# A change to a kernel

A Trainium2 kernel in Tile for eight cores. Each change is traced through the code before it is run; then its result is given, and at the end why.

## The inputs

From the reference program:

~~~python
D_MODEL = 1024
BATCH = 1
SEQ = 512
DEPTH = 2
CTX_LEN = 256
GRID_W = 64
D_MIX = D_MODEL
D_S5 = D_MIX // 2
D_LRU = D_MIX - D_S5
S5_GROUP_CH = 16
S5_GROUPS = D_S5 // S5_GROUP_CH
S5_STATE = 64
LRU_HEADS = 8
LRU_HEAD_DIM = D_LRU // LRU_HEADS
LRU_CONV = 4
LRU_PAD = (2, 1)
LRU_C = 8.0
D_FF = 2816
FFN_CONV = 3
N_DIR = 2
N_MOD = 6
LN_EPS = 1e-6
DEEPNORM_ALPHA = (2 * DEPTH) ** 0.25
DEEPNORM_BETA = (8 * DEPTH) ** -0.25
kernel_name = "hybrid_s5_rglru_convffn_deepnorm_dit"
~~~

The reference program's inputs, by name, type and shape, before any split over the cores:

~~~text
x: bfloat16 [1, 512, 1024]
c: bfloat16 [1, 1024]
ctx: bfloat16 [1, 256, 1024]
c_ctx: bfloat16 [1024]
w_mod: bfloat16 [2, 1024, 6144]
b_mod: bfloat16 [2, 6144]
w_in: bfloat16 [2, 1024, 1536]
s5_lam_re: bfloat16 [2, 2, 32, 64]
s5_lam_im: bfloat16 [2, 2, 32, 64]
s5_log_dt: bfloat16 [2, 2, 32]
s5_b_re: bfloat16 [2, 2, 32, 64, 16]
s5_b_im: bfloat16 [2, 2, 32, 64, 16]
s5_c_re: bfloat16 [2, 2, 32, 16, 64]
s5_c_im: bfloat16 [2, 2, 32, 16, 64]
s5_d: bfloat16 [2, 512]
s5_w_glu: bfloat16 [2, 512, 512]
s5_b_glu: bfloat16 [2, 512]
lru_conv_w: bfloat16 [2, 4, 512]
lru_conv_b: bfloat16 [2, 512]
lru_w_a: bfloat16 [2, 2, 8, 64, 64]
lru_b_a: bfloat16 [2, 2, 512]
lru_w_x: bfloat16 [2, 2, 8, 64, 64]
lru_b_x: bfloat16 [2, 2, 512]
lru_lam: bfloat16 [2, 2, 512]
w_out: bfloat16 [2, 1024, 1024]
ln1_g: bfloat16 [2, 1024]
ln1_b: bfloat16 [2, 1024]
ffn_w_up: bfloat16 [2, 1024, 5632]
ffn_conv_w: bfloat16 [2, 3, 3, 2816]
ffn_conv_b: bfloat16 [2, 2816]
ffn_w_down: bfloat16 [2, 2816, 1024]
ln2_g: bfloat16 [2, 1024]
ln2_b: bfloat16 [2, 1024]
~~~

## The kernel

This version passes the check below. Parts that the changes do not touch are left out, as marked.

~~~python
import math
import numpy as np
import concourse.bass as bass
from concourse import mybir
AF = mybir.ActivationFunctionType
ALU = mybir.AluOpType
f32 = mybir.dt.float32
bf = mybir.dt.bfloat16
i32 = mybir.dt.int32
MUL, ADD, SUB = ALU.mult, ALU.add, ALU.subtract
ALPHA = 4.0 ** 0.25
EPS = 1e-6
TWO_PI = 2.0 * math.pi
G8 = [list(range(8))]
NTX, NTC, NT = 64, 32, 96
def input_shard_spec():
    S = ("core_a", "core_b", "hbm")
    return {
        "x": (None, S, None), "ctx": (None, S, None),
        "w_mod": (None, None, S), "b_mod": (None, S),
        "s5_lam_re": (None, None, S, None), "s5_lam_im": (None, None, S, None),
        "s5_log_dt": (None, None, S),
# ... lines 23 to 28 left out
        "ffn_conv_w": (None, None, None, S), "ffn_conv_b": (None, S),
    }
def kernel(tc, ins, outs):
    with tc.sbuf_pool(name="const", bufs=1) as cp, tc.sbuf_pool(name="work", bufs=1) as wp, \
            tc.psum_pool(name="ps", bufs=8) as pp:
        Kern(tc, ins, outs, cp, wp, pp).run()
OWN = (0, 2, 8)
class Kern:
    def __init__(self, tc, ins, outs, cp, wp, pp):
        self.tc, self.nc, self.ins, self.outs = tc, tc.nc, ins, outs
        self.cp, self.wp, self.pp = cp, wp, pp
        self.L = ins["w_in"].shape[0]
    def bank(self, shape, dt=f32, name="pb"):
        return self.pp.tile(shape, dt, name=name, tag="b")
    def tmp(self, shape, dt=f32, name="tmp", tag=None, bufs=None):
        if tag is None:
            n = int(np.prod(shape[1:]))
            tag, bufs = ("w3", 4) if dt in (f32, i32) and n > 384 else ("w1", 9)
        return self.wp.tile(shape, dt, name=name, tag=tag, bufs=bufs)
    def exchange(self, out_ap, in_ap, **kw):
        with self.tc.collective(replica_groups=G8, shared_outs=[out_ap], sems=1) as cc:
            (recv,) = cc.sems
            cc.remote_dma_broadcast_einops(out_ap, in_ap, remote_sem=recv, **kw)
            cc.wait_inc(recv, 16, acquire=[out_ap])
    def pump(self, n=10000):
        while n > 0 and self.bg:
            try:
                if next(self.bg[0]) == "tail":
                    return
                n -= 1
            except StopIteration:
                self.bg.pop(0)
    def step(self, gen, n):
        for _ in range(n):
            next(gen, None)
    def gate(self, tile_ap, src_ap):
        self.nc.gpsimd.tensor_copy(tile_ap, src_ap)
    def run(self):
        E = mybir.EngineType
        with self.tc.manual_schedule(engines={E.PE, E.Activation, E.DVE, E.Pool}):
            self.body()
    def body(self):
        L = self.L
        self.bg, self.AV, self.Af, self.wj = [], {}, {}, {}
        self.filler = 0
        self.KS = ((0, 4), (4, 8))
        self.zeros()
        self.load_first()
# ... lines 77 to 117 left out
        for l in range(L):
# ... lines 119 to 123 left out
            self.close_stage(l, nt2, 2, "up")
            if not last:
                self.bg = [self.s5_prep(l + 1)]
            self.ffn(l, nt2)
            self.down(l, nt2)
            if not last:
                self.close_stage(l, nt2, 5, "in")
                self.vectors(l + 1, 3)
            nt = nt2
        self.finish()
    def keep(self, out, n):
        for _ in range(n):
            self.nc.tensor.matmul(out, self.identb, self.ib[:, 0:out.shape[-1]], start=True, stop=True, skip_group_check=True)
    def zeros(self):
        nc, cp = self.nc, self.cp
        self.R1 = cp.tile([128, 8, 9, 32], bf, name="R1")
        self.R2 = cp.tile([128, 8, 9, 32], bf, name="R2")
        self.bp = cp.tile([128, 8, 32], bf, name="bpad")
        self.A1 = cp.tile([128, 4, 8, 32], bf, name="A1p")
        self.XL = cp.tile([128, 774], bf, name="XL")
        self.up = cp.tile([128, 3, 10, 66], bf, name="upad")
        self.upc = cp.tile([128, 3, 258], bf, name="upadc")
        self.rm = cp.tile([32, 128], bf, name="rowM")
        self.rowL = cp.tile([32, 128], bf, name="rowL")
        self.rowB = cp.tile([128, 128], bf, name="rowB")
        for t in (self.rm, self.rowL, self.rowB, self.A1, self.bp):
            nc.vector.memset(t[:], 0.0)
    def rows_to_cols(self, rows, n, cols):
        p = self.bank([128, n], bf, "ptr")
        self.nc.tensor.transpose(p[:], rows[0:n, :], self.identb[0:n, 0:n])
        self.nc.vector.tensor_copy(cols[:, 0:n], p[:])
    def load_first(self):
        nc, ins, cp, L = self.nc, self.ins, self.cp, self.L
# ... lines 157 to 163 left out
        ib = cp.tile([128, 256], bf, name="identb")
# ... lines 165 to 170 left out
        wm = cp.tile([128, L, 8, 768], bf, name="wmod", tag="big2")
        self.wmod = [wm[:, l] for l in range(L)]
        self.xrow = self.wp.tile([96, 1024], bf, name="xrow", tag="PB", bufs=1)
# ... lines 174 to 177 left out
        self.rlam = cp.tile([L, 128], bf, name="rowlam")
        nc.scalar.dma_start(out=self.rlam[:].rearrange("l (d p) -> l d p", d=2), in_=ins["lru_lam"][:, :, :])
        self.colM = cp.tile([128, 32], f32, name="colM")
        self.rows_to_cols(rm, 32, self.colM)
        self.onesf = cp.tile([128, 96], f32, name="onesf")
        nc.vector.memset(self.onesf[:], 1.0 / 1024.0)
        self.ones_c = cp.tile([128, 1], bf, name="ones_c")
# ... lines 185 to 188 left out
        self.sel4 = cp.tile([4, 2, 128], bf, name="sel4")
        self.s4t = s4t
        self.beta = cp.tile([96, 16], bf, name="beta")
        nc.vector.memset(self.beta[:], 0.0)
        self.ones1 = cp.tile([1, 128], bf, name="ones1")
        nc.vector.memset(self.ones1[:], 1.0)
        self.junk = cp.tile([128, 1], f32, name="junk")
        self.half1 = cp.tile([128, 96], bf, name="half1")[64:65]
        nc.vector.memset(self.half1, 0.5)
        self.win, self.wup, self.wdown = {}, {}, {}
    def load_mod(self, l):
        src = self.ins["w_mod"][l].rearrange("(k p) n -> p k n", p=128)
        for k in range(0, 8, 4):
            self.nc.sync.dma_start(out=self.wmod[l][:, k:k + 4, :], in_=src[:, k:k + 4, :])
    def load_s5(self):
        nc, ins, cp, L = self.nc, self.ins, self.cp, self.L
# ... lines 205 to 215 left out
        self.rs = rs = cp.tile([32, 128], bf, name="rowS")
        for i, nm in enumerate(("s5_lam_re", "s5_lam_im")):
            nc.gpsimd.dma_start(out=rs[8 * L * i:8 * L * (i + 1), :].rearrange("r (h p) -> r h p", h=2),
                                in_=ins[nm][:, :, :, :].rearrange("l d g p -> (l d g) p").unsqueeze(1).to_broadcast([8 * L, 2, 64]))
        self.logdt = cp.tile([1, 8 * L], bf, name="logdt")
        nc.gpsimd.dma_start(out=self.logdt[:], in_=ins["s5_log_dt"][:, :, :].rearrange("l d g -> (l d g)").unsqueeze(0))
        self.crow = cp.tile([128, self.n_row], f32, name="crow")
# ... lines 223 to 225 left out
        A = self.rowL
# ... lines 227 to 245 left out
        self.swap = cp.tile([128, 128], bf, name="swap")
        nc.sync.dma_start(out=self.swap[:], in_=swt[:, :])
        self.B1 = cp.tile([128, 8 * L, 16], bf, name="B1")
        for i, nm in enumerate(("s5_b_re", "s5_b_im")):
            nc.sync.dma_start(out=self.B1[64 * i:64 * i + 64], in_=ins[nm][:, :, :, :, :].rearrange("l d g p c -> p (l d g) c"))
        self.crows = cp.tile([128, L, 2, 64], bf, name="crows")
        for i, nm in enumerate(("s5_c_re", "s5_c_im")):
            nc.sync.dma_start(out=self.crows[:, :, i, :], in_=ins[nm][:, :, :, :, :].rearrange("l d g c p -> (d g c) l p"))
        self.idf = idf
        self.colS = cp.tile([128, 32], f32, name="colS")
        self.sgn = cp.tile([128, 2], f32, name="sgn")
# ... lines 257 to 260 left out
        self.sgs = cp.tile([128, 1], f32, name="sgs")
        nc.vector.memset(self.sgs[0:64], 1.0 - 2e-5)
        nc.vector.memset(self.sgs[64:128], 2e-5 - 1.0)
        self.halfpi = cp.tile([128, 1], f32, name="halfpi")
        nc.vector.memset(self.halfpi[:], math.pi / 2)
        self.one_c = cp.tile([128, 1], f32, name="one_c")
        nc.vector.memset(self.one_c[:], 1.0)
    def load_lru(self):
        nc, ins, cp, L = self.nc, self.ins, self.cp, self.L
        self.colA = cp.tile([128, 32], f32, name="colA")
        self.WA = cp.tile([128, L, 128], bf, name="WA")
        self.WX = cp.tile([128, L, 128], bf, name="WX")
        for t, nm in ((self.WA, "lru_w_a"), (self.WX, "lru_w_x")):
            nc.gpsimd.memset(t[:], 0.0)
            for d in range(2):
                nc.sync.dma_start(out=t[64 * d:64 * d + 64, :, 64 * d:64 * d + 64],
                                  in_=ins[nm][:, d, 0, :, :].rearrange("l i j -> i l j"))
    def load_rows(self, gate):
        nc, ins, cp, L = self.nc, self.ins, self.cp, self.L
        nc.sync.dma_start(out=self.sel4[:].rearrange("p a b -> p (a b)"), in_=self.s4t[:, :])
        B = self.rowB
# ... lines 282 to 302 left out
        self.colB = cp.tile([128, 128], f32, name="colB")
    def load_late(self):
        gate = self.PB[0:1, 0:1]
        for l in range(1, self.L):
            self.gate(self.wmod[l][0:1, 0:5:4, 0:1], gate.unsqueeze(2).to_broadcast([1, 2, 1]))
            self.load_mod(l)
        self.load_up(0, gate)
        self.load_layer(0, gate)
    def load_win(self, l, gate=None):
        nc, cp = self.nc, self.cp
        t = cp.tile([128, 8, 256], bf, name="win", tag="win")
        if gate is not None:
            self.gate(t[0:1, 0, 0:256:64], gate.to_broadcast([1, 4]))
        src = self.ins["w_in"][l].rearrange("(k p) n -> p k n", p=128)
        for j, base in enumerate((0, 1024, 512, 512)):
            nc.sync.dma_start(out=t[:, :, 64 * j:64 * j + 64], in_=src[:, :, bass.ds(self.pid * 64 + base, 64)])
        self.win[l] = t
    def load_layer(self, l, gate):
        nc, cp, ins = self.nc, self.cp, self.ins
        wog = cp.tile([128, 8, 1536], bf, name="wog", tag="big1")
# ... lines 323 to 335 left out
    def load_up(self, l, gate):
        nc, cp, ins = self.nc, self.cp, self.ins
        wu = cp.tile([128, 8, 704], bf, name="wup", tag="wup")
        for j in range(2):
            self.gate(wu[0:1, 0, 352 * j:352 * j + 1], gate)
        src = ins["ffn_w_up"][l].rearrange("(k p) n -> p k n", p=128)
        for j, base in enumerate((0, 2816)):
            nc.sync.dma_start(out=wu[:, :, 352 * j:352 * j + 352], in_=src[:, :, bass.ds(self.pid * 352 + base, 352)])
        self.wupt = wu
    def load_down(self, l, half, gate):
        nc, cp, ins = self.nc, self.cp, self.ins
        wd = cp.tile([128, 8, 3, 512], bf, name="wdown", tag=f"big{half + 1}")
        if gate is not None:
            self.gate(wd[0:1, 0, :, 0:1], gate.unsqueeze(2).to_broadcast([1, 3, 1]))
        src = ins["ffn_w_down"][l].rearrange("(r f) n -> f r n", f=352)[:, :, 512 * half:512 * half + 512]
        for m in range(3):
            mm = 128 if m < 2 else 96
            nc.sync.dma_start(out=wd[0:mm, :, m, :], in_=src[128 * m:128 * m + mm])
        self.wdown[half] = wd
    def silu(self):
        nc, cp, L = self.nc, self.cp, self.L
        th = cp.tile([128, 16], f32, name="sil_t")
        nc.scalar.activation(th[:], self.colM[:, 0:16], AF.Tanh, scale=0.5)
        s1 = cp.tile([128, 16], f32, name="sil_s")
        nc.vector.scalar_tensor_tensor(out=s1[:], in0=th[:], scalar=1.0, in1=self.colM[:, 0:16], op0=ADD, op1=MUL)
        self.sil = cp.tile([128, 8, 2], bf, name="sil")
        nc.vector.tensor_scalar(out=self.sil[:].rearrange("p k j -> p j k"), in0=s1[:].rearrange("p (j k) -> p j k", j=2),
                                scalar1=0.5, scalar2=None, op0=MUL)
        self.mods = cp.tile([128, L, 12], f32, name="mods")
        self.MOD = cp.tile([128, L, 96], f32, name="MOD")
    def mod(self, l):
        nc, cp, L = self.nc, self.cp, self.L
        p = self.bank([128, 6, 2], f32, "pmod")
        for i in range(6):
            for k in range(8):
                nc.tensor.matmul(p[:, i, :], self.wmod[l][:, k, 128 * i:128 * i + 128], self.sil[:, k, :],
                                 start=(k == 0), stop=(k == 7))
        b = 16 + 6 * l
        nc.vector.tensor_tensor(out=self.mods[:, l, :].rearrange("p (i j) -> p i j", j=2), in0=p[:],
                                in1=self.colM[:, b:b + 6].unsqueeze(2).to_broadcast([128, 6, 2]), op=ADD)
        self.exchange(self.MOD[:, l, :].rearrange("p (r f) -> p r f", r=8), self.mods[:, l, :], repeat="R p f -> S p R f")
    def modv(self, l, q):
        return self.MOD[:, l, 16 * q:16 * q + 16].rearrange("p (k j) -> p k j", j=2)
    def ln_consts(self):
        nc, cp, L = self.nc, self.cp, self.L
        V, n = nc.vector, 8 * L
        self.rows_to_cols(self.rowB, 128, self.colB)
        ln = self.colB[:, 0:4 * n].rearrange("p (n t m) -> p n t m", n=2, t=2)
        g, b = ln[:, :, 0, :], ln[:, :, 1, :]
        self.GV = GV = cp.tile([128, 2, n, 5], f32, name="GV")
        V.tensor_copy(GV[:, :, :, 0], g)
        V.tensor_copy(GV[:, :, :, 3], b)
    def ln_means(self):
        nc, cp, L = self.nc, self.cp, self.L
# ... lines 390 to 396 left out
        SV = cp.tile([128, 2 * n, 2, 6], bf, name="SV")
# ... lines 398 to 405 left out
        self.KC = cp.tile([96, 2 * L, 5], f32, name="KC")
# ... lines 407 to 410 left out
        self.AG = cp.tile([128, 2, 2, n], f32, name="AGB")
        V.tensor_scalar(out=self.AG[:], in0=ln, scalar1=ALPHA, scalar2=None, op0=MUL)
    def vectors(self, l, q):
        nc, cp, L = self.nc, self.cp, self.L
        V = nc.vector
        key = "in" if q == 0 else "up"
        AV = cp.tile([128, 8, 2, 4], bf, name="AV" + key, tag="AV" + key, bufs=1)
        Af = cp.tile([128, 8, 2], f32, name="Af" + key, tag="Af" + key, bufs=1)
# ... lines 419 to 432 left out
    def corrections(self, key, l):
        nc, cp = self.nc, self.cp
        W, n = (self.win[l], 256) if key == "in" else (self.wupt, 704)
        step = 256 if key == "in" else 352
        wj = cp.tile([8, n], bf, name="wj" + key, tag="wj" + key, bufs=1)
        ps = []
# ... lines 439 to 445 left out
        def copies():
            for a, p in ps:
                nc.scalar.copy(wj[:, a:a + step], p)
        return copies
    def segs(self, nt):
        return ((0, 0, NTX),) if nt <= NTX else ((0, 0, NTX), (1, NTX, nt))
    def send(self, parts, nt, rows_fn, first=None, between=None):
        cp, wp = self.cp, self.wp
        self.H = [wp.tile([128, 8, b - a, nt], bf, name=f"H{h}", tag=f"H{h}", bufs=1) for h, (a, b) in enumerate(self.KS)]
        self.Rw = wp.tile([16, 8, nt], bf, name="Rw", tag="Rw", bufs=1)
        Hf = [h[:].rearrange("p r k n -> p r (k n)") for h in self.H]
        with self.tc.collective(replica_groups=G8, shared_outs=[Hf[0], Hf[1], self.Rw[:]], sems=3) as cc:
            def rows(rw):
                cc.remote_dma_broadcast_einops(self.Rw[:], rw[:], remote_sem=cc.sems[2], repeat="R p f -> S p R f")
                cc.wait_inc(cc.sems[2], 16, acquire=[self.Rw[:]])
# ... lines 461 to 469 left out
    def token_scales(self, nt):
        self.PB = self.wp.tile([128, 768], f32, name="PB", tag="PB", bufs=1)
        self.rhs_rows = [self.Rw[0:8, :, a:b] for j, a, b in self.segs(nt)]
        for j, a, b in self.segs(nt):
            n = 8 * (b - a)
            p = self.bank([128, n], f32, "pPB")
            self.nc.tensor.matmul(p[:].rearrange("p (r n) -> p r n", r=8), self.selP, self.Rw[:, :, a:b], start=True, stop=True)
            self.nc.scalar.copy(self.PB[:, 512 * j:512 * j + n], p[:])
    def squares(self, t, h, nt):
        nc = self.nc
        s = slice(*self.KS[h])
        nc.scalar.copy(self.tb[:, s, :], t[:, s, 0:nt])
        nc.scalar.activation(self.sq[:, s, :], t[:, s, 0:nt], AF.Square)
    def col1(self, nm, n=1, dt=f32):
        return self.wp.tile([96, n], dt, name=nm, tag="c_" + nm, bufs=1)
    def std(self, D, nt, out, meanwhile=None):
        V = self.nc.vector
        ve, R = self.col1("ve"), self.wp.tile([96, 1], f32, name="rstd", tag="c_rstd", bufs=4)
        V.tensor_scalar(out=ve[0:nt], in0=D, scalar1=0.0, scalar2=EPS, op0=ALU.min, op1=SUB)
        self.nc.scalar.activation(out, ve[0:nt], AF.Sqrt, scale=-1.0)
        if meanwhile is not None:
            meanwhile()
        V.reciprocal(R[0:nt], out)
        return R[0:nt]
    def moments(self, nt, ln):
        nc = self.nc
        V = nc.vector
# ... lines 497 to 507 left out
        S = self.col1("S", 6)[0:nt]
# ... lines 509 to 513 left out
    def token_rows(self, nt, ln, between=None, before=None):
        nc = self.nc
        V = nc.vector
        if before is not None:
            before()
        S = self.moments(nt, ln)
        M = S[:, 0:1]
        D = self.col1("D", 2)[0:nt]
        b4 = self.col1("b4", 4)[0:nt]
        if ln is None:
            V.scalar_tensor_tensor(out=D[:, 0:1], in0=M, scalar=M, in1=S[:, 4:5], op0=MUL, op1=SUB)
            P = self.std(D[:, 0:1], nt, b4[:, 3:4])
            V.tensor_scalar(out=b4[:, 0:1], in0=M, scalar1=-1.0, scalar2=None, op0=MUL)
            V.memset(b4[:, 1:3], 0.0)
        else:
# ... lines 529 to 533 left out
            def centered():
                V.scalar_tensor_tensor(out=nC, in0=kc[:, 0:3], scalar=M, in1=S[:, 1:4], op0=MUL, op1=SUB)
                V.tensor_scalar(out=b4[:, 0:1], in0=M, scalar1=-1.0, scalar2=None, op0=MUL)
                V.scalar_tensor_tensor(out=w3, in0=nC[:, 1:2], scalar=M, in1=D[:, 1:2], op0=MUL, op1=SUB)
            def shifted():
                V.tensor_tensor(out=b4[:, 2:3], in0=nM2, in1=s, op=MUL)
            R = self.std(D[:, 0:1], nt, s, centered)
# ... lines 541 to 546 left out
            P = self.col1("P")[0:nt]
# ... lines 548 to 550 left out
        be = self.beta
# ... lines 552 to 559 left out
        rw = self.wp.tile([16, nt], bf, name="rows", tag="rows", bufs=1)
        V.tensor_copy(rw[:], pr[:])
        return rw
    def new_squares(self, nt):
        self.tb = self.wp.tile([128, 8, nt], bf, name="tb16", tag="w1", bufs=9)
        self.sq = self.wp.tile([128, 8, nt], bf, name="sq16", tag="sq16", bufs=1)
    def scaled(self, t, h, nt, key):
        nc = self.nc
        n = self.KS[h][1] - self.KS[h][0]
        hs = self.wp.tile([128, n, nt], bf, name="hs", tag="hs", bufs=2)
        s = slice(*self.KS[h])
        for j, a, b in self.segs(nt):
            nc.vector.tensor_tensor(out=hs[:, :, a:b], in0=t[:, s, a:b],
                                    in1=self.Af[key][:, s, j:j + 1].to_broadcast([128, n, b - a]), op=MUL)
        return hs
    def open_stage(self, nt):
        def rows():
            self.step(self.common, 3)
            self.step(self.prep, 3)
            self.step(self.common, 3)
            for h in range(2):
                self.squares(self.x0, h, nt)
            self.load_rows(self.H[0][0:1, 0, 0, 0:1])
            self.lru_common()
            self.step(self.prep, 1)
            self.filler = 12
            return self.token_rows(nt, None, begin)
        def begin():
            self.warm(AF.Sin)
            self.corrections("in", 0)()
            self.in_half(0, 0)
            self.step(self.prep, 2)
        self.send(lambda h: self.scaled(self.x0, h, nt, "in"), nt, rows)
    def warm(self, func):
        self.nc.scalar.activation(self.junk[:], self.one_c[:], func)
    def residual(self, l, nt, gq, h, t):
        nc = self.nc
        s = slice(*self.KS[h])
        G = self.modv(l, gq)
        for j, a, b in self.segs(nt):
            nc.vector.tensor_tensor(out=t[:, s, a:b], in0=self.mix[h][:, :, a:b],
                                    in1=G[:, s, j:j + 1].to_broadcast([128, self.KS[h][1] - self.KS[h][0], b - a]), op=MUL)
        nc.vector.tensor_tensor(out=t[:, s, :], in0=t[:, s, :], in1=self.XA[:, s, 0:nt], op=ADD)
    def close_stage(self, l, nt, gq, key):
        nc = self.nc
        V = nc.vector
# ... lines 606 to 609 left out
        def part(h):
            self.residual(l, nt, gq, h, t)
            hs = self.scaled(t, h, nt, key)
            self.squares(t, h, nt)
            return hs
# ... lines 615 to 624 left out
        M, R = self.M_R
        loc = self.wp.tile([96, 4], bf, name="loc", tag="loc", bufs=1)[0:nt]
# ... lines 627 to 642 left out
        XA = self.wp.tile([128, 8, nt], f32, name="XA", tag="XA", bufs=2)
        self.XA = XA
        def broadcast_a():
            pl = self.bank([4, nt], f32, "ploc")
            nc.tensor.matmul(pl[:], loc, self.identb[0:nt, 0:nt], start=True, stop=True)
            lr = self.wp.tile([4, nt], bf, name="locr", tag="locr", bufs=1)
            V.tensor_copy(lr[:], pl[:])
            self.lr = lr
        def broadcast_b():
# ... lines 652 to 655 left out
            rm = self.wp.tile([128, 2, nt], f32, name="rm", tag="rm", bufs=1)
# ... lines 657 to 665 left out
    def reduce_angle(self, x, n, cp, name, two=False):
        nc = self.nc
        ni = self.tmp([128, n], i32, name + "i") if n > 100 else cp.tile([128, n], i32, name=name + "i", tag=f"ri{n}", bufs=1)
        nc.vector.tensor_scalar(out=ni[:], in0=x, scalar1=1.0 / TWO_PI, scalar2=None, op0=MUL)
        c1 = float(np.float32(6.28125)) if two else float(np.float32(TWO_PI))
        c2 = TWO_PI - 6.28125
        r = self.tmp([128, n], f32, name + "r") if n > 100 else cp.tile([128, n], f32, name=name + "r", tag=f"rr{n}", bufs=2)
        nc.vector.scalar_tensor_tensor(out=r[:], in0=ni[:], scalar=-c1, in1=x, op0=MUL, op1=ADD)
        if two:
            nc.vector.scalar_tensor_tensor(out=r[:], in0=ni[:], scalar=-c2, in1=r[:], op0=MUL, op1=ADD)
        return r
    def sincos(self, r, n, s_out, c_out, name, scale=1.0 - 2e-5):
        nc = self.nc
        a = self.tmp([128, n], f32, name + "a")
        nc.scalar.activation(s_out, r[:], AF.Sin, scale=scale)
        nc.scalar.activation(a[:], r[:], AF.Abs)
        cosine = lambda out: nc.scalar.activation(out, a[:], AF.Sin, scale=-1.0, bias=self.halfpi[:])
        if c_out is None:
            return cosine
        cosine(c_out)
    def s5_common(self):
        nc, cp, wp, L = self.nc, self.cp, self.wp, self.L
# ... lines 688 to 692 left out
        T = lambda nm: cp.tile([128, n], f32, name="s5" + nm)
        V, TT = nc.vector, nc.vector.tensor_tensor
# ... lines 695 to 700 left out
        self.PR = cp.tile([128, n, 17], f32, name="PR")
        self.PI = cp.tile([128, n, 17], f32, name="PI")
# ... lines 703 to 705 left out
        def powers(dst, base):
            TT(out=dst[:].rearrange("p (l d g e) -> p l d g e", l=L, d=2, g=4)[:, :, d],
               in0=base[:].rearrange("p (l d g) -> p l d g", l=L, d=2)[:, :, d].unsqueeze(3).to_broadcast([128, L, 4, 17]),
               in1=self.eidx[:, d, :].unsqueeze(1).unsqueeze(1).to_broadcast([128, L, 4, 17]), op=MUL)
# ... lines 710 to 743 left out
        G = nc.gpsimd
        GT = G.tensor_tensor
# ... lines 746 to 773 left out
        self.b1 = cp.tile([128, n, 16], f32, name="b1t")
        self.b2 = cp.tile([128, n, 16], f32, name="b2t")
        self.c1 = cp.tile([128, n, 16], f32, name="c1t")
        self.c2 = cp.tile([128, n, 16], f32, name="c2t")
        yield
        yield from self.s5_layer(0)
    def s5_layer(self, l):
        nc = self.nc
        V, TT = nc.vector, nc.vector.tensor_tensor
# ... lines 783 to 804 left out
    def s5_prep(self, l):
        nc, cp, wp = self.nc, self.cp, self.wp
        o = 8 * l
        R1, R2, bp = self.R1, self.R2, self.bp
        def grp(t3, g2):
            return t3.rearrange("p (a b) c -> p a b c", b=2)[:, :, g2]
        def cmul(eng, dst, a, n, ne, eo, g2, x, y, op):
            pick = lambda t: grp(t[:, o + a:o + a + n], g2)
            P = lambda t: pick(t)[:, :, eo:eo + ne].unsqueeze(3).to_broadcast([128, n // 2, ne, 16])
            Q = lambda t: pick(t).unsqueeze(2).to_broadcast([128, n // 2, ne, 16])
            tag, bufs = ("cm", 2) if eng is nc.gpsimd else ("w1", 9)
            ta = self.tmp([128, n // 2, ne, 16], f32, "ta", tag=tag, bufs=bufs)
            tb = self.tmp([128, n // 2, ne, 16], f32, "tb", tag=tag, bufs=bufs)
            eng.tensor_tensor(out=ta[:], in0=P(self.PR), in1=Q(x), op=MUL)
            eng.tensor_tensor(out=tb[:], in0=P(self.PI), in1=Q(y), op=MUL)
            out = dst.rearrange("p (a b) e c -> p a b e c", b=2)[:, :, g2, :, 16 * g2:16 * g2 + 16]
            return lambda: eng.tensor_tensor(out=out, in0=ta[:], in1=tb[:], op=op)
        def series(todo):
            last = None
            for args in todo:
                add = cmul(*args)
                if args[0] is nc.gpsimd:
                    add()
                    add = None
                if last is not None:
                    last()
                last = add
                yield
            if last is not None:
                last()
        def turned(eng):
            for a, b in ((0, 64), (64, 0)):
                eng.tensor_copy(R2[a:a + 64], R1[b:b + 64])
        def r_products(eng, R, x, y, op):
            return series([(eng, R[:, a:a + 4], a, 4, 9, 8, g2, x, y, op) for g2 in range(2) for a in (0, 4)])
        COS = cp.tile([128, 2, 4, 97], f32, name="COS", tag="COS")
        SIN = cp.tile([128, 2, 4, 97], f32, name="SIN", tag="SIN")
        A8 = cp.tile([128, 2, 4, 97], f32, name="A8", tag="A8")
# ... lines 843 to 867 left out
        LS1 = cp.tile([128, 8, 2, 128], bf, name="LS1", tag="LS1")
        LS2 = cp.tile([128, 8, 2, 128], bf, name="LS2", tag="LS2")
        A1 = self.A1
        def a_products(q):
            return series([(nc.vector, A1[:], 4 * q, 4, 8, 0, g2, self.b1, self.b2, ADD) for g2 in range(2)])
        def state_weights(q):
            p = self.bank([128, 8, 128], bf, "pls")
            for j in range(8):
                dg, h = j // 2, j % 2
                nc.tensor.transpose(p[:, j, :], A1[:, dg, 4 * h:4 * h + 4, :].rearrange("p a b -> p (a b)"), self.identb[:])
            v = lambda t: t[:, 4 * q:4 * q + 4].rearrange("p a h m -> p (a h) m")
            def second():
                halves = lambda t: t.rearrange("p a (h c) -> p a h c", h=2)
                nc.scalar.copy(halves(v(LS2))[:, :, ::-1, :], halves(p[:]))
            def firsts(copy=nc.scalar.copy):
                copy(v(LS1), p[:])
            return firsts, second
        TO = cp.tile([128, 2, 2, 256], bf, name="TO", tag="TO")
        self.s5 = dict(LS1=LS1, LS2=LS2, R1=R1, R2=R2, TO=TO, COS=COS, SIN=SIN, A8=A8)
        def response(pr_):
            p = self.bank([128, 2, 256], f32, "pto")
            for tau in range(8):
                hp, t4 = tau // 4, tau % 4
                first = True
                for d in range(2):
                    for g2 in range(2):
# ... lines 894 to 900 left out
                        nc.tensor.matmul(out, bp[:, dg, :], rhs.rearrange("p a b -> p (a b)"),
                                         start=(first and hp == 0), stop=True, skip_group_check=True)
                        first = False
            for hp in range(2):
                nc.tensor.matmul(p[:, hp, 128 * hp:128 * hp + 128], self.identb, self.Dd[:, pr_, :],
                                 start=False, stop=True, skip_group_check=True)
            return lambda: nc.scalar.copy(TO[:, pr_], p[:])
        def blocks():
            for g2 in range(2):
                nc.vector.tensor_copy(grp(bp[:], g2)[:, :, 16 * g2:16 * g2 + 16], grp(self.b1[:, o:o + 8, :], g2))
# ... lines 911 to 957 left out
    def skip_diag(self, l):
        self.Dd = self.cp.tile([128, 2, 128], bf, name="Dd", tag="Dd")
        for q in range(2):
            D = self.acol["D"] + 2 * l + q
            if l:
                self.nc.scalar.activation(self.Dd[:, q, :], self.identb, AF.Identity, scale=self.colA[:, D:D + 1])
            else:
                self.nc.vector.tensor_scalar(out=self.Dd[:, q, :], in0=self.identb, scalar1=self.colA[:, D:D + 1],
                                             scalar2=None, op0=MUL)
    def lru_decay(self):
        nc, cp, L = self.nc, self.cp, self.L
        lam_c = cp.tile([128, L], f32, name="lrulam")
        self.rows_to_cols(self.rlam, L, lam_c)
        lam = lam_c[:]
        T = lambda nm: cp.tile([128, L], f32, name="lru" + nm)
# ... lines 973 to 978 left out
        def rest():
            nc.gpsimd.tensor_tensor(out=sp[:], in0=rl[:], in1=ln[:], op=ADD)
            nc.gpsimd.tensor_scalar(out=self.sp4[:], in0=sp[:], scalar1=4.0, scalar2=None, op0=MUL)
            nc.gpsimd.tensor_scalar(out=self.sm4[:], in0=sp[:], scalar1=-4.0, scalar2=None, op0=MUL)
        self.lru_rest = rest
    def lru_common(self):
        nc, cp, L = self.nc, self.cp, self.L
        self.lru_rest()
        a = self.acol
        T = lambda nm: cp.tile([128, L], f32, name="lru" + nm)
        self.hba, self.hbx = T("hba"), T("hbx")
        for dst, nm in ((self.hba, "lru_b_a"), (self.hbx, "lru_b_x")):
            nc.gpsimd.tensor_scalar(out=dst[:], in0=self.colA[:, a[nm]:a[nm] + L], scalar1=0.5, scalar2=None, op0=MUL)
        self.cdiag = cp.tile([128, 4 * L, 128], bf, name="cdiag")
        for q in range(4 * L):
            c = a["cw"] + q
            nc.scalar.activation(self.cdiag[:, q, :], self.identb, AF.Identity, scale=self.colA[:, c:c + 1])
    def ffn_prep(self, l, eng, ms=(0, 1, 2)):
        nc, cp, b, L = self.nc, self.cp, self.bcol, self.L
        if 0 in ms:
            self.fd = cp.tile([128, 9, 3, 128], bf, name="fdiag", tag="fdiag")
            self.fb = []
        for m in ms:
            for t in range(9):
                c = b["fw"] + 9 * L * m + l * 9 + t if m < 2 else b["fw2"] + l * 9 + t
                if eng is nc.scalar:
                    eng.activation(self.fd[:, t, m, :], self.identb, AF.Identity, scale=self.colB[:, c:c + 1])
                else:
                    eng.tensor_scalar(out=self.fd[:, t, m, :], in0=self.identb, scalar1=self.colB[:, c:c + 1],
                                      scalar2=None, op0=MUL)
            c = b["fb"] + L * m + l if m < 2 else b["fb2"] + l
            self.fb.append(self.colB[:, c:c + 1])
    def x_in(self):
        nc = self.nc
        p = self.bank([128, 8, 96], bf, "pxt")
        for k in range(8):
            nc.tensor.transpose(p[:, k, :], self.xrow[:, 128 * k:128 * k + 128], self.identb[0:96, 0:96])
        self.x0 = self.tmp([128, 8, 96], bf, "x0")
        nc.vector.tensor_copy(self.x0[:], p[:])
        self.XA = self.wp.tile([128, 8, 96], f32, name="XA", tag="XA", bufs=2)
        def affine():
            nc.gpsimd.tensor_scalar(out=self.XA[:], in0=self.x0[:], scalar1=ALPHA, scalar2=None, op0=MUL)
        self.broadcast = (lambda: None), affine
    def in_half(self, l, h, pieces=(0, 1, 2, 3)):
        nc, W = self.nc, self.win[l]
        if h == 0 and 0 in pieces:
            self.pin = [[self.bank([128, 512], f32, f"px{m}"), self.bank([128, 256], f32, f"pc{m}")] for m in range(2)]
        for i, (m, (j, a, b)) in enumerate((m, seg) for m in (1, 0) for seg in self.segs(NT)):
            if i in pieces:
                o = self.pin[m][j][:].rearrange("p (r n) -> p r n", r=8)
                for k in range(self.KS[h][1] - self.KS[h][0]):
                    nc.tensor.matmul(o, W[:, self.KS[h][0] + k, 128 * m:128 * m + 128], self.H[h][:, :, k, a:b],
                                     start=(h == 0 and k == 0), stop=False, skip_group_check=True)
    def in_close(self, l):
        self.in_rows(l, (0, 1))
        for i in (2, 3):
            self.in_half(l, 1, (i,))
            self.in_rows(l, (i,))
    def in_rows(self, l, pieces=(0, 1, 2, 3)):
        wj = self.wj["in"]
        for i, (m, (j, a, b)) in enumerate((m, seg) for m in (1, 0) for seg in self.segs(NT)):
            if i in pieces:
                self.nc.tensor.matmul(self.pin[m][j][:].rearrange("p (r n) -> p r n", r=8), wj[:, 128 * m:128 * m + 128],
                                      self.rhs_rows[j], start=False, stop=True, skip_group_check=True)
    def inproj(self, l, nt):
        nc, ps = self.nc, self.pin
        XL, PB = self.XL, self.PB
        self.ug = self.tmp([128, 768], bf, "ug")
        V = nc.vector
# ... lines 1048 to 1055 left out
    def mixers(self, l, last):
        nc = self.nc
        ug, XL = self.ug, self.XL
        V, ACT, G, PE = nc.vector, nc.scalar, nc.gpsimd, nc.tensor
        s5 = self.s5
        COS, SIN, A8 = s5["COS"], s5["SIN"], s5["A8"]
        tmp = self.tmp
# ... lines 1063 to 1067 left out
        U = self.wp.tile([128, 2, 192], bf, name="U", tag="U")
        for i, (pr, t) in enumerate((pr, t) for pr in range(2) for t in range(4)):
            d, src = U[32 * t:32 * t + 32, pr, :], ug[32 * pr:32 * pr + 32, t::4]
            (G if l and i % 2 else V).tensor_copy(d, src)
        if l == 0:
            weights = s5["weights"](1)
            weights[0](V.tensor_copy)
        XC = tmp([128, 768], bf, "XC")
# ... lines 1076 to 1079 left out
        mz = self.wp.tile([128, 3, 4, 97], f32, name="mz", tag="mz", bufs=1)
        Z = [mz[:, 0], mz[:, 1]]
        IX = [mz[:, 2], tmp([128, 4, 97], f32, "IX1", tag="IX1", bufs=1)[:]]
        V.memset(Z[0][:, :, 0:1], 0.0)
        V.memset(Z[1][:, :, 96:97], 0.0)
        CG = tmp([128, 2, 4, 97], bf, "CG")
        SG = tmp([128, 2, 4, 97], bf, "SG")
# ... lines 1087 to 1103 left out
        def gates(Wt, dst, hb):
            for a, n in ((256, 512), (0, 256)):
                pg = self.bank([128, n], f32, "pg")
                PE.matmul(pg[:], Wt[:, l, :], XC[:, a:a + n], start=True, stop=True)
                ACT.activation(dst[:, a:a + n], pg[:], AF.Tanh, scale=0.5, bias=hb[:, l:l + 1])
        fl = lambda t: t.rearrange("p g q -> p (g q)")
        def rotate(d, between=None):
            step = slice(None, None, 1 if d == 0 else -1)
            V.tensor_tensor_scan(fl(IX[d])[:, step], fl(A8[:, d])[:, step], fl(Z[d])[:, step], 0.0, MUL, ADD)
            if between is not None:
                between()
            G.tensor_tensor(out=CG[:, d], in0=IX[d], in1=COS[:, d], op=MUL)
            V.tensor_tensor(out=SG[:, d], in0=IX[d], in1=SIN[:, d], op=MUL)
# ... lines 1117 to 1137 left out
        def drive():
            V.scalar_tensor_tensor(out=a2[:], in0=a2[:], scalar=1.0, in1=tq[:], op0=ADD, op1=MUL)
            ACT.activation(tq[:], a2[:], AF.Sqrt, scale=0.25)
            self.warm(AF.Gelu_apprx_tanh)
# ... lines 1142 to 1148 left out
        HS = tmp([128, 768], bf, "HS")
# ... lines 1150 to 1152 left out
        py = self.bank([128, 2, 2, 96], f32, "py")
        mm = [[], [], []]
        for pr in range(2):
            for h in range(2):
                for hp in range(2):
                    mm[1].append((pr, h, s5["TO"][:, pr, hp, 128 * h:128 * h + 128], U[:, pr, hp::2], 0, 96))
                for d in range(2):
                    for R, X in ((s5["R2"], SG), (s5["R1"], CG)):
# ... lines 1161 to 1169 left out
        mm = mm[0] + mm[1] + mm[2]
        for i, (pr, h, w, x, a, b) in enumerate(mm):
            PE.matmul(py[:, pr, h, a:b], w, x, start=(i == 0), stop=(i == len(mm) - 1), skip_group_check=True)
        gg = tmp([128, 768], bf, "gg")
# ... lines 1174 to 1176 left out
        ACT.activation(gy[:, :, :, 0:8], pv[:, :, 32:96].rearrange("p q (s j) -> p q s j", s=8), AF.Gelu_apprx_tanh)
        if not last:
            ACT.activation(gy[:, :, :, 8:12], pv[:, :, 0:32].rearrange("p q (s j) -> p q s j", s=8), AF.Gelu_apprx_tanh)
        nt = NTX if last else NT
        Y = self.wp.tile([128, 8, NT], bf, name="Ymix", tag="Ymix")
        HL = tmp([128, 768], bf, "HL")
# ... lines 1183 to 1185 left out
        V.tensor_tensor(out=Y[64:128, :, 0:NTX], in0=hv(HL, 256, 768), in1=hv(gg, 256, 768), op=MUL)
        if not last:
            V.tensor_tensor(out=Y[64:128, :, NTX:NT], in0=hv(HL, 0, 256), in1=hv(gg, 0, 256), op=MUL)
        for i, (pr, h, t) in enumerate((pr, h, t) for pr in range(2) for h in range(2) for t in range(4)):
            d, src = Y[32 * pr:32 * pr + 32, :, 4 * h + t:nt:8], gy[32 * t:32 * t + 32, 2 * pr + h, :, 0:nt // 8]
            if i in (0, 3, 6, 9, 12, 14):
# ... lines 1192 to 1194 left out
        self.Yr = self.wp.tile([128, 8, nt], bf, name="Yr", tag="Yr")
# ... lines 1196 to 1205 left out
    def glu_out(self, l, nt):
# ... lines 1207 to 1219 left out
        Yg = self.tmp([128, 8, nt], bf, "Yg")
        nc.vector.tensor_copy(Yg[64:128], Yr[64:128])
        for q in range(2):
            c = slice(4 * q, 4 * q + 4)
            nc.vector.scalar_tensor_tensor(out=Yg[0:64, c], in0=th[:, c], scalar=1.0, in1=Yr[0:64, c], op0=ADD, op1=MUL)
        self.mix = []
        self.KS = ((0, 3), (3, 8))
        for q in range(2):
            n = self.KS[q][1] - self.KS[q][0]
            p = self.bank([128, n, nt], f32, "pmix")
            for c in ((0, 1, 2, 3), (4, 5, 6, 7)):
                for k in range(n):
                    o = self.KS[q][0] + k
                    for r in c:
                        nc.tensor.matmul(p[:, k, :], self.wout[:, r, 128 * o:128 * o + 128], Yg[:, r, :],
                                         start=(k == 0 and r == 0), stop=(k == n - 1 and r == 7), skip_group_check=True)
            self.mix.append(p)
    def up_begin(self, m, nt):
        segs = self.segs(nt)
        self.up_m, self.up_nt = m, nt
        self.pup = [[self.bank([128, 8, b - a], f32, f"{nm}{j}") for j, a, b in segs] for nm in ("pu", "pv")]
        self.up_half(0, (0, 1))
    def up_half(self, h, which):
        for w in which:
            for j, a, b in self.segs(self.up_nt):
                self.up_mm(0, w, self.pup[w][j], j, a, b, (h,))
    def up_close(self, w):
        for j, a, b in self.segs(self.up_nt):
            self.up_mm(0, w, self.pup[w][j], j, a, b, (), close=True)
    def up_rest(self, i):
        if i:
            self.up_close(0)
        self.up_half(1, (i,))
        if i:
            self.up_close(1)
    def up_early(self, i):
        (j, a, b), = self.segs(self.up_nt)
        k0, k1 = self.KS[1]
        ks = (range(k0, k0 + 2), range(k0 + 2, k1))[i]
        if i:
            self.up_mm(0, 0, self.pup[0][j], j, a, b, (), close=True)
        for k in ks:
            self.nc.tensor.matmul(self.pup[1][j][0:128], self.wupt[:, k, 352:480], self.H[1][:, :, k - k0, a:b],
                                  start=False, stop=False, skip_group_check=True)
        if i:
            self.up_mm(0, 1, self.pup[1][j], j, a, b, (), close=True)
    def up_mm(self, m, w, p, j, a, b, halves, rs=slice(0, 8), close=False):
        M = 128 if m < 2 else 96
        c = slice(352 * w + 128 * m, 352 * w + 128 * m + M)
        for h in halves:
            for k in range(self.KS[h][1] - self.KS[h][0]):
                self.nc.tensor.matmul(p[0:M, rs], self.wupt[:, self.KS[h][0] + k, c], self.H[h][:, rs, k, a:b],
                                      start=(h == 0 and k == 0), stop=False, skip_group_check=True)
        if close:
            self.nc.tensor.matmul(p[0:M, rs], self.wj["up"][:, c], self.rhs_rows[j][:, rs], start=False, stop=True,
                                  skip_group_check=True)
    def ffn(self, l, nt):
        nc = self.nc
        V, PE = nc.vector, nc.tensor
        act = self.wp.tile([128, 8, 3, nt], bf, name="actt", tag="mz", bufs=1)
# ... lines 1280 to 1284 left out
        PB = self.PB
        PBv = [PB[:, 0:512].rearrange("p (r n) -> p r n", r=8), PB[:, 512:768].rearrange("p (r n) -> p r n", r=8)]
        R = lambda m: 128 if m < 2 else 96
        def project(m, w):
            ps = []
            for j, a, b in segs:
                p = self.bank([128, 8, b - a], f32, ("pu", "pv")[w] + str(j))
                self.up_mm(m, w, p, j, a, b, (0, 1), close=True)
                ps.append(p)
            return ps
        def put_u(m, ps):
            M = R(m)
            for j, a, b in segs:
                o = self.up[0:M, m, 1:9, 1:65] if j == 0 else self.upc[0:M, m, 1:257].rearrange("p (r n) -> p r n", r=8)
                V.tensor_tensor(out=o, in0=ps[j][0:M], in1=PBv[j][0:M], op=MUL)
        def put_v(m, ps):
            M, out = R(m), []
            for j, a, b in segs:
                v = self.tmp([128, 8, b - a], bf, "vx", tag=f"v{j}", bufs=2)
                V.tensor_tensor(out=v[0:M], in0=ps[j][0:M], in1=PBv[j][0:M], op=MUL)
                out.append(v)
            return out
        def column(m, t):
            b, L = self.bcol, self.L
            c = b["fw"] + 9 * L * m + l * 9 + t if m < 2 else b["fw2"] + l * 9 + t
            return self.colB[0:R(m), c:c + 1]
        def tap(m, t):
            di, dj = t // 3, t % 3
            return self.up[0:R(m), m, di:di + 8, dj:dj + 64]
        def some_taps(m):
            acc = self.tmp([128, 8, 64], f32, "acc")[0:R(m)]
            for i, t in enumerate(OWN):
                if i == 0:
                    V.tensor_scalar(out=acc, in0=tap(m, t), scalar1=column(m, t), scalar2=None, op0=MUL)
                else:
                    V.scalar_tensor_tensor(out=acc, in0=tap(m, t), scalar=column(m, t), in1=acc, op0=MUL, op1=ADD)
            return acc
        def conv(m, acc=None):
            M, out = R(m), []
            for j, a, b in segs:
                pc = self.bank([128, 8, b - a], f32, f"pcv{j}")
                taps = [t for t in range(9) if acc is None or t not in OWN]
                for t in taps if j == 0 else range(3):
                    if j == 0:
                        PE.matmul(pc[0:M], self.fd[0:M, t, m, 0:M], tap(m, t), start=(t == taps[0]), stop=(t == taps[-1]))
                    else:
                        PE.matmul(pc[0:M].rearrange("p r n -> p (r n)"), self.fd[0:M, 3 + t, m, 0:M],
                                  self.upc[0:M, m, t:t + 256], start=(t == 0), stop=(t == 2))
                g = self.tmp([128, 8, b - a], bf, "ga", tag=f"g{j}", bufs=2)
                src = pc[0:M]
                if acc is not None and j == 0:
                    V.tensor_tensor(out=acc, in0=acc, in1=src, op=ADD)
                    src = acc
                nc.scalar.activation(g[0:M], src, AF.Gelu_apprx_tanh, bias=self.fb[m][0:M])
                out.append(g)
            return out
        def put_act(m, gs, vs):
            M = R(m)
            for j, a, b in segs:
                V.tensor_tensor(out=act[0:M, :, m, a:b], in0=gs[j][0:M], in1=vs[j][0:M], op=MUL)
        put_u(0, self.pup[0])
        v0 = put_v(0, self.pup[1])
        if l == self.L - 1:
            self.broadcast[0]()
            acc = some_taps(0)
            u1 = project(1, 0)
            put_u(1, u1)
            g0 = conv(0, acc)
            self.broadcast[1]()
            acc = some_taps(1)
            u2 = project(2, 0)
            put_u(2, u2)
            g1 = conv(1, acc)
            put_act(0, g0, v0)
            acc = some_taps(2)
            v1 = put_v(1, project(1, 1))
            g2 = conv(2, acc)
            put_act(1, g1, v1)
        else:
            self.broadcast[0]()
            u1 = project(1, 0)
            self.pump(3)
            if l == 0:
                self.ffn_prep(0, nc.scalar, (2,))
            self.pump(1)
            g0 = conv(0, some_taps(0))
            self.broadcast[1]()
            self.pump(2)
            put_u(1, u1)
            put_act(0, g0, v0)
            self.pump(2)
            v1 = project(1, 1)
            v1 = put_v(1, v1)
            self.pump(1)
            acc = some_taps(1)
            u2 = project(2, 0)
            put_u(2, u2)
            self.pump(2)
            g1 = conv(1, acc)
            acc = some_taps(2)
            self.pump(2)
            put_act(1, g1, v1)
            g2 = conv(2, acc)
            if l + 1 < self.L:
                self.vectors(l + 1, 0)
# ... lines 1390 to 1399 left out
        self.ar = self.wp.tile([128, 8, 3 * nt], bf, name="actr", tag="actr")
# ... lines 1401 to 1407 left out
            self.load_up(l + 1, self.ar[0:1, 0, 0:1])
            self.ffn_prep(l + 1, V)
    def down(self, l, nt):
        nc = self.nc
        A = self.ar[:].rearrange("p r (m n) -> p r m n", m=3)
        self.mix = []
        self.KS = ((0, 5), (5, 8)) if l == self.L - 1 else ((0, 4), (4, 8))
        for q in range(2):
            n = self.KS[q][1] - self.KS[q][0]
            p = self.bank([128, n, nt], f32, "pdn")
            if q == 0 and l == self.L - 1:
                self.keep(p[:].rearrange("p k n -> p (k n)")[:, 0:256], 12)
            for k in range(n):
                i, o = 0, self.KS[q][0] + k
                for r in range(8):
                    for m in range(3):
                        M = 128 if m < 2 else 96
# ... lines 1425 to 1428 left out
    def finish(self):
        nc, l, nt = self.nc, self.L - 1, NTX
        V = nc.vector
        rows = self.cp.tile([64, 2, 1024], bf, name="gbrow", tag="fdiag")
        for i, nm in enumerate(("ln2_g", "ln2_b")):
            nc.sync.dma_start(out=rows[:, i, :], in_=self.ins[nm][l, :].partition_broadcast(64))
        identf = self.cp.tile([128, 128], f32, name="identf", tag="LS1")
# ... lines 1436 to 1441 left out
        for h in range(2):
            self.residual(l, nt, 5, h, t)
            self.squares(t, h, nt)
            if h == 1:
                S = self.moments(nt, None)
            for k in range(*self.KS[h]):
                nc.tensor.transpose(pt[k // 4][:, 128 * (k % 4):128 * (k % 4) + 128], t[:, k, :], identf[:])
        D = self.col1("D", 2)[0:nt]
        V.scalar_tensor_tensor(out=D[:, 0:1], in0=S[:, 0:1], scalar=S[:, 0:1], in1=S[:, 4:5], op0=MUL, op1=SUB)
        sd = self.col1("s2")[0:nt]
        R = self.std(D[:, 0:1], nt, sd)
# ... lines 1453 to 1455 left out
        fr = [self.cp.tile([64, 8, b - a], bf, name=f"fr{h}", tag=("big1", "big2", "wup")[h]) for h, (a, b) in enumerate(parts)]
        with self.tc.collective(replica_groups=G8, shared_outs=[f[:] for f in fr], sems=3) as cc:
            for h, (a, b) in enumerate(parts):
                fb = self.wp.tile([64, b - a], bf, name=f"fb{h}", tag=("H0", "H1", "hs")[h], bufs=2 if h == 2 else 1)
# ... lines 1460 to 1467 left out
        o = self.outs[0][0].rearrange("(r p) n -> p r n", p=64)
        for h, (a, b) in enumerate(parts):
            (nc.sync, nc.scalar, nc.sync)[h].dma_start(out=o[:, :, a:b], in_=fr[h][:])
~~~

## The check

Each version is built for the chip and then run in the instruction-level simulator with its race detector on. The run must end, and the outputs must be finite and agree with the reference within bounds. A version can fail by a data race, a semaphore race, a deadlock, NaN or inf, wrong values, a read of memory that it has not written, or a refusal by the build. The simulator fills memory that was never written with NaN and refuses most reads of bytes that still belong to an earlier tile. Tile gives a tile its slot at its first write; tiles of one tag take their slots in the order in which the code first writes them, while other ready work may be reordered; a deadlock over slots is found when the kernel is built.

## Change 1, to the kernel above

~~~diff
--- before.py
+++ after.py
@@ -32,7 +32,8 @@
     with tc.sbuf_pool(name="const", bufs=1) as cp, tc.sbuf_pool(name="work", bufs=1) as wp, \
             tc.psum_pool(name="ps", bufs=8) as pp:
         Kern(tc, ins, outs, cp, wp, pp).run()
-OWN = (0, 2, 8)
+def own(l, m):
+    return (0, 1, 2, 6, 7, 8) if l == 0 and m == 0 else (0, 2, 8)
 class Kern:
     def __init__(self, tc, ins, outs, cp, wp, pp):
         self.tc, self.nc, self.ins, self.outs = tc, tc.nc, ins, outs
@@ -999,7 +1000,7 @@
             self.fd = cp.tile([128, 9, 3, 128], bf, name="fdiag", tag="fdiag")
             self.fb = []
         for m in ms:
-            for t in range(9):
+            for t in (t for t in range(9) if t not in own(l, m)):
                 c = b["fw"] + 9 * L * m + l * 9 + t if m < 2 else b["fw2"] + l * 9 + t
                 if eng is nc.scalar:
                     eng.activation(self.fd[:, t, m, :], self.identb, AF.Identity, scale=self.colB[:, c:c + 1])
@@ -1223,7 +1224,7 @@
             c = slice(4 * q, 4 * q + 4)
             nc.vector.scalar_tensor_tensor(out=Yg[0:64, c], in0=th[:, c], scalar=1.0, in1=Yr[0:64, c], op0=ADD, op1=MUL)
         self.mix = []
-        self.KS = ((0, 3), (3, 8))
+        self.KS = ((0, 4), (4, 8))
         for q in range(2):
             n = self.KS[q][1] - self.KS[q][0]
             p = self.bank([128, n, nt], f32, "pmix")
@@ -1312,8 +1313,9 @@
             di, dj = t // 3, t % 3
             return self.up[0:R(m), m, di:di + 8, dj:dj + 64]
         def some_taps(m):
-            acc = self.tmp([128, 8, 64], f32, "acc")[0:R(m)]
-            for i, t in enumerate(OWN):
+            acc = (self.cp.tile([128, 8, 64], f32, name="acc", tag="TO") if m == 0 and l == 0 else
+                   self.tmp([128, 8, 64], f32, "acc"))[0:R(m)]
+            for i, t in enumerate(own(l, m)):
                 if i == 0:
                     V.tensor_scalar(out=acc, in0=tap(m, t), scalar1=column(m, t), scalar2=None, op0=MUL)
                 else:
@@ -1323,7 +1325,7 @@
             M, out = R(m), []
             for j, a, b in segs:
                 pc = self.bank([128, 8, b - a], f32, f"pcv{j}")
-                taps = [t for t in range(9) if acc is None or t not in OWN]
+                taps = [t for t in range(9) if acc is None or t not in own(l, m)]
                 for t in taps if j == 0 else range(3):
                     if j == 0:
                         PE.matmul(pc[0:M], self.fd[0:M, t, m, 0:M], tap(m, t), start=(t == taps[0]), stop=(t == taps[-1]))
@@ -1343,6 +1345,8 @@
             for j, a, b in segs:
                 V.tensor_tensor(out=act[0:M, :, m, a:b], in0=gs[j][0:M], in1=vs[j][0:M], op=MUL)
         put_u(0, self.pup[0])
+        if l == 0:
+            acc = some_taps(0)
         v0 = put_v(0, self.pup[1])
         if l == self.L - 1:
             self.broadcast[0]()
@@ -1367,7 +1371,7 @@
             if l == 0:
                 self.ffn_prep(0, nc.scalar, (2,))
             self.pump(1)
-            g0 = conv(0, some_taps(0))
+            g0 = conv(0, acc)
             self.broadcast[1]()
             self.pump(2)
             put_u(1, u1)
@@ -1411,7 +1415,7 @@
         nc = self.nc
         A = self.ar[:].rearrange("p r (m n) -> p r m n", m=3)
         self.mix = []
-        self.KS = ((0, 5), (5, 8)) if l == self.L - 1 else ((0, 4), (4, 8))
+        self.KS = ((0, 5), (5, 8))
         for q in range(2):
             n = self.KS[q][1] - self.KS[q][0]
             p = self.bank([128, n, nt], f32, "pdn")
~~~

### Trace

1. The hunks, in order.
 - `OWN` becomes `own(l, m)`: six taps for layer 0, m 0, and (0, 2, 8) otherwise.
 - `ffn_prep` no longer writes the diagonals `fd[:, t, m, :]` (tag fdiag) of own taps.
 - `glu_out` sets `KS` to ((0, 4), (4, 8)). This touches `mix` banks, `H0`, `H1` and `hs`.
 - `some_taps` puts the accumulator for l 0, m 0 in pool `cp`, tag "TO", and loops over `own`.
 - `conv` skips `own(l, m)`.
 - `ffn` calls `some_taps(0)` before `put_v(0, ...)` on layer 0, and `conv(0, acc)` takes that result.
 - `down` uses ((0, 5), (5, 8)) on both layers.

2. Is an unwritten diagonal of `fd` read?
 - Layer 0, m 0: `ffn_prep` writes t = 3, 4, 5. In `conv` the image segment has taps [3, 4, 5], start at 3, stop at 5. The context segment reads `self.fd[0:M, 3 + t, m, 0:M]` for t 0..2, which is 3, 4, 5 again.
 - Layer 0, m 1 and m 2: 1, 3, 4, 5, 6, 7 are written. The image reads those six and the context reads 3, 4, 5.
 - Layer 1: `ffn_prep(l + 1, V)` passes l = 1, so all m have 1, 3, 4, 5, 6, 7 written. `conv` with l = 1 reads the same six, with nt = 64 and no context segment.
 - Every printed `conv` call passes an accumulator, so the nine-tap list under `acc is None` is never formed. Writer and reader use the same function with the same l and m, so the sets agree.

3. Is the convolution sum still complete? For layer 0, m 0 the vector engine does taps 0, 1, 2, 6, 7, 8 and TensorE does 3, 4, 5: nine, each once. `some_taps` starts with i = 0 as a plain multiply, which writes all 512 columns of `acc`, and the next five accumulate. `conv` then adds the bank with `V.tensor_tensor(out=acc, in0=acc, in1=src, op=ADD)`, with one PSUM input. Gelu reads `acc` only for the image; for the context it reads its own bank.

4. Names and scopes. In `for t in (t for t in range(9) if t not in own(l, m))` the inner t is local to the generator, and m does not change while it runs. In `ffn`, `acc` is assigned when l is 0; with DEPTH 2 the else branch runs only for l 0, and layer 1 assigns its own before use. Both printed uses of `OWN` are replaced; the left-out lines cannot be checked for others.

5. Do the moved reads find written bytes? `some_taps(0)` follows `put_u(0, self.pup[0])`, which writes `up[0:128, 0, 1:9, 1:65]`. The border and `colB` were needed before, at a later point of the same function; nothing printed between the two points writes either. Tile orders the vector engine's own read after write. The operands `acc` and `tap` start at partition 0, so the quadrants agree and both lie in SBUF.

6. Does "TO" fit? TO is 2·2·256 bf16 = 2048 bytes per partition; `acc` is 8·64 fp32 = 2048 bytes. The slot does not grow, and `w3` loses one tenant.

7. Is the single "TO" slot a deadlock? The order of first writes is TO of layer 0, then `acc`, then TO of layer 1.
 - TO of layer 0: its printed readers are the `mm[1]` matmuls of `mixers(0)`, earlier on PE than `ffn(0)`. The first tap on the vector engine can wait for them.
 - TO of layer 1 is written by `nc.scalar.copy(TO[:, pr_], p[:])` in `response`, and must wait for the Gelu reading `acc`. If that copy were issued before `conv(0, acc)`, ScalarE would hold the copy ahead of the Gelu it waits for, and a cycle would form.
 - `self.bg` becomes `[self.s5_prep(l + 1)]` just before `ffn`. Before `conv(0, acc)` the printed calls are `pump(3)` and `pump(1)`: four `next` calls. The convolution responses need R products for both directions and both g2; `r_products` runs four `cmul` calls with a yield after each. So `response` likely comes later than the fourth `next`. Part of the generator and of `ffn` before `put_u` is left out, so this rests on the printed data dependency.

8. Does later `put_v(0, ...)` block anything? The six tap operations hold `pv` banks a little longer. They wait on nothing from PE other than the finished mixers, and `project(1, 0)` still comes after `put_v`. The queue advances.

9. `KS` after `glu_out`: banks are [128, 4, 96] fp32 = 1536 bytes twice, in place of 1152 and 1920. The start flag is k 0, r 0, once per bank. `residual`, `scaled`, `squares`, `send` and `up_mm` all index through `KS`. On layer 1, `up_early` takes range(4, 6) and range(6, 8): all of H1, indexed k − 4 from 0 to 3.

10. `KS` after `down` on layer 0: banks [128, 5, 96] = 1920 bytes and [128, 3, 96] = 1152, both inside 2 KiB. `H0` becomes 8·5·96·2 = 7680 bytes and `H1`, no longer 5 wide, 6144; the old maxima were 6144 and 7680, the same sum. `hs` still peaks at 5·96·2 = 960.
 `in_half(1, h)` runs k over 5 then 3, weights `W[:, KS[h][0] + k]` covering 0..4 and 5..7. `H` is made in `send` from the same `KS`, which `glu_out(1)` changes only after the input projection. The left-out lines of `close_stage`, `send` and `down` cannot be checked for a fixed split, yet the passing code ran unequal splits through all three.

11. Weighing. No certain fault appears. The riskiest new access is `acc` in the "TO" slot; it is likely closed by `g0 = conv(0, acc)` coming after only four pumped steps, with `response` later. The remaining doubt lies in left-out lines. The forecast is that the version passes.

Verdict before the run: it passes the check (chance of passing: 85 in 100).

### Result

The version passed the check.

## Why change 1 passed

A near version deadlocked:

~~~text
concourse.bass_interp.DeadlockException: Deadlock detected!
Tile pv0_1564 (needed by I-1565, InstMatmult from kernel.py::1272) is waiting for a slot of tag 'b' of pool 'ps' (bufs=8); all of that tag's slots are held by pB2_1509, pRM_1494, pc_1519, pc_1523, pcv0_1481, pcv1_1488, pu0_1425, pu1_1435.
Tile rkr_1469 (needed by I-1470, InstTensorScalarPtr from kernel.py::674) is waiting for a slot of tag 'w3' of pool 'work' (bufs=4); all of that tag's slots are held by acc_1410, angk_1448, dn_1226, rki_1467.
If the tiles on a line above must be live at the same time, raise bufs= for their tag or give some of them another tag.
[cut]
~~~

From that version to this one:

~~~diff
--- before.py
+++ after.py
@@ -1314,5 +1314,6 @@
             return self.up[0:R(m), m, di:di + 8, dj:dj + 64]
         def some_taps(m):
-            acc = self.tmp([128, 8, 64], f32, "acc")[0:R(m)]
+            acc = (self.cp.tile([128, 8, 64], f32, name="acc", tag="TO") if m == 0 and l == 0 else
+                   self.tmp([128, 8, 64], f32, "acc"))[0:R(m)]
             for i, t in enumerate(own(l, m)):
                 if i == 0:
~~~

The place most likely to break was the slot that the early accumulator occupies. Because `acc = some_taps(0)` now runs before `put_v(0, self.pup[1])`, the accumulator stays live from there until the Gelu inside `conv(0, acc)`, across `self.pump(3)` and `self.pump(1)`, which emit steps of `s5_prep(1)`.

In the near version it came from `self.tmp([128, 8, 64], f32, "acc")`: 512 fp32 columns, so tag `w3` with `bufs` 4. Its message lists the four `w3` holders as `acc_1410, angk_1448, dn_1226, rki_1467`, while `rkr_1469`, needed by a `reduce_angle` instruction, waits for a fifth. `acc` can be freed only after the convolution, and `pv0_1564` waits in turn on the eight held banks of tag `b`. That the `w3` wait blocks the vector engine ahead of the work that would free those banks is likely; the message names the two waits, not the link.

The two versions differ only in `self.cp.tile([128, 8, 64], f32, name="acc", tag="TO")`. It leaves `w3` with three of those holders, so `rkr` gets a slot. The rule, from the message and the pool code, is that tiles of one tag live together must not exceed `bufs`. TO itself is idle then: the layer 0 matmuls have read it, and layer 1's `TO[:, pr_]` copy comes later, as the clean build agrees.

On a chip. No chip run of this version is shown, and a pass in the simulator leaves that open.

The trace in hindsight. The forecast was right. Step 7 carried it, testing the one-slot TO tag for a cycle; its placing of `response` after the pumped steps partly rests on left-out lines of the generator, and the build settles that doubt. The real risk was touched only in step 6, "`w3` loses one tenant": true, but no count of the four `w3` slots during the pumps followed, so the reason for the TO tag was not found. Step 8 judged bank pressure without counting the eight slots of tag `b`. The sizes recount: TO and `acc` 2048 bytes each, `H0` 7680, `H1` 6144, banks 1920 and 1152. Steps 4 and 10 left unseen lines open; the pass settles them for the simulator.

To carry over. When a tile's first write is moved earlier past other code that allocates from the same tag, count that tag's live tiles over the whole new span against its `bufs`, and check the same for any tag it is moved to.
